# A change to a kernel

A Trainium2 kernel in Tile. Each change is traced through the code before it is run; then its result is given, and at the end why.

## The inputs

From the reference program:

~~~python
D_MODEL = 1024
BATCH = 1
SEQ = 1024
DEPTH = 2
GRID_W = 64
CTX_LEN = 256
Q_BLOCK = 128
ROPE_THETA = 10000.0
EPS = 1e-6
N_MOD = 6
MLA_HEADS = 8
MLA_NOPE = 64
MLA_ROPE = 32
MLA_V = 64
MLA_Q_RANK = 384
MLA_KV_RANK = 256
POOL_WINDOWS = (2, 4, 8, 16)
POOL_WIDTH = 512
POOL_GROUP = POOL_WIDTH // len(POOL_WINDOWS)
MIX0_IN = MLA_Q_RANK + MLA_KV_RANK + MLA_ROPE + POOL_WIDTH
MIX0_OUT = MLA_HEADS * MLA_V + POOL_WIDTH
GQA_HEADS = 8
GQA_KV_HEADS = 2
GQA_HEAD_DIM = 128
GQA_GROUP = GQA_HEADS // GQA_KV_HEADS
GQA_Q_W = GQA_HEADS * GQA_HEAD_DIM
GQA_KV_W = GQA_KV_HEADS * GQA_HEAD_DIM
D_FF = 2816
CONV_W = 3
N_EVEN = (DEPTH + 1) // 2
N_ODD = DEPTH // 2
kernel_name = 'hybrid_mla_pool_gqa_convffn_dit'
_drawn_inputs = setup_inputs
def setup_inputs(seed: int = 0) -> dict:
    key = jax.random.key(seed)
    ks = iter(jax.random.split(key, 32))
    D = D_MODEL
    def normal(shape, scale=1.0):
        return jax.random.normal(next(ks), shape, jnp.float32) * scale
    def gain(shape):
        return 1.0 + 0.05 * normal(shape)
    return {
        'x': normal((BATCH, SEQ, D)),
        'c': normal((BATCH, D)),
        'ctx': normal((BATCH, CTX_LEN, D)),
        'c_ctx': normal((D,)),
        'w_mod': normal((DEPTH, D, N_MOD * D), D ** -0.5),
        'b_mod': normal((DEPTH, N_MOD * D), 0.02),
        'mix0_w_in': normal((N_EVEN, D, MIX0_IN), D ** -0.5),
        'mla_g_q': gain((N_EVEN, MLA_Q_RANK)),
        'mla_w_uq': normal((N_EVEN, MLA_Q_RANK, MLA_HEADS * (MLA_NOPE + MLA_ROPE)), MLA_Q_RANK ** -0.5),
        'mla_g_kv': gain((N_EVEN, MLA_KV_RANK)),
        'mla_w_uk': normal((N_EVEN, MLA_KV_RANK, MLA_HEADS * MLA_NOPE), MLA_KV_RANK ** -0.5),
        'mla_w_uv': normal((N_EVEN, MLA_KV_RANK, MLA_HEADS * MLA_V), MLA_KV_RANK ** -0.5),
        'pool_w': normal((N_EVEN, len(POOL_WINDOWS), POOL_GROUP, POOL_GROUP), POOL_GROUP ** -0.5),
        'pool_scale': gain((N_EVEN, POOL_WIDTH)),
        'mix0_w_out': normal((N_EVEN, MIX0_OUT, D), MIX0_OUT ** -0.5),
        'gqa_w_in': normal((N_ODD, D, GQA_Q_W + 2 * GQA_KV_W), D ** -0.5),
        'gqa_g_q': gain((N_ODD, GQA_HEAD_DIM)),
        'gqa_g_k': gain((N_ODD, GQA_HEAD_DIM)),
        'gqa_w_out': normal((N_ODD, GQA_Q_W, D), GQA_Q_W ** -0.5),
        'ffn_w_up': normal((DEPTH, D, 2 * D_FF), D ** -0.5),
        'ffn_conv_w': normal((DEPTH, CONV_W, D_FF), CONV_W ** -0.5),
        'ffn_conv_b': normal((DEPTH, D_FF), 0.02),
        'ffn_w_down': normal((DEPTH, D_FF, D), D_FF ** -0.5),
        'g_final': gain((D,)),
    }
def setup_inputs(seed=0):
    import zlib
    import numpy as np
    out = dict(_drawn_inputs(seed))
    spreads = {}
    factors = {'ctx': 3.414,
     'mla_g_q': 8.0,
     'mla_g_kv': 5.288,
     'gqa_g_q': 8.0,
     'gqa_g_k': 8.0,
     'ffn_conv_b': 5.111}
    for name, (base, spread) in spreads.items():
        noise = np.random.default_rng([zlib.crc32(name.encode()), seed]).standard_normal(out[name].shape)
        drawn = base * np.exp(spread * noise) if base else spread * noise
        out[name] = __import__('jax').numpy.asarray(drawn.astype(out[name].dtype))
    for name, factor in factors.items():
        out[name] = (out[name] * factor).astype(out[name].dtype)
    return out
~~~

## The kernel

This version passes the check below. Parts that the changes do not touch are left out, as marked.

~~~python
from itertools import cycle, repeat
import numpy as np
import concourse.bass as bass
import concourse.tile as tile
from concourse import mybir
F32 = mybir.dt.float32
F32R = mybir.dt.float32r
BF16 = mybir.dt.bfloat16
AF = mybir.ActivationFunctionType
ALU = mybir.AluOpType
AX = mybir.AxisListType
PSUM = bass.MemoryType.PSUM
# ... lines 13 to 34 left out
def backbone(tc, a):
    nc = tc.nc
    V, S, P, PE, dma = nc.vector, nc.scalar, nc.gpsimd, nc.tensor, nc.sync
    live = []
    def pool(name, bufs, side, space=None):
# ... lines 40 to 71 left out
    def wload(src, n=1024, p=None, tag="w", bufs=2, halves=True):
# ... lines 73 to 75 left out
        def split(act=False, later=False, small=None):
            hi, lo = [p.tile([128, 1024], F32R, name=f"w{z}", tag=tag + z if halves else tag, bufs=bufs) for z in "hl"]
            if small is not None:
                small += small_split(hi, lo, raw, n)
                return hi, lo
            def low(eng=V):
                eng.tensor_sub(lo[:, :n], raw[:, :n], f32(hi[:, :n]))
                return hi, lo
            if act:
                S.copy(hi[:, :n], raw[:, :n])
            else:
                P.tensor_scalar(out=hi[:, :n], in0=raw[:, :n], scalar1=1.0, scalar2=0.0, op0=ALU.mult, op1=ALU.add)
            return low if later else low()
        return split
# ... lines 90 to 116 left out
    def newton(v, ss, n, width, tmp, dst):
# ... lines 118 to 121 left out
        def rest():
            V.tensor_mul(ln, dst, dst)
            V.scalar_tensor_tensor(out=v, in0=ln, scalar=-0.5, in1=v, op0=ALU.mult, op1=ALU.mult)
            V.scalar_tensor_tensor(out=dst, in0=v, scalar=1.5, in1=dst, op0=ALU.add, op1=ALU.mult)
        return rest
    def add_squares(xs, n, tmp, eng=None, acc=None):
        for j, x in enumerate(xs):
# ... lines 129 to 131 left out
            else:
                sq = tmp("y", n)
                S.activation(sq, x, AF.Square)
                (eng or (V if j >= len(xs) - 2 else P)).tensor_add(acc, acc, sq)
        return acc
    def squares(xs, n, tmp, eng=None, acc=None):
# ... lines 138 to 142 left out
    def total(sq, n, psb):
        _, hi, lo = sq
# ... lines 145 to 148 left out
    def rms_of(sq, n, width, tmp, psb, dst):
        newton(sq[0], total(sq, n, psb), n, width, tmp, dst)()
# ... lines 151 to 160 left out
    def modulate1(k, x, r, n, m, first, tmp, dst, pool=True, tag=None):
# ... lines 162 to 206 left out
    def mod_cols(l, n, k, whos, wm=None, spare="y"):
        i = n * 8 + k
        wm = wm or mod_load(l, n, k)
        for j, w in enumerate(whos):
            if j == len(whos) - 1:
                out = wm
            else:
                out = tmp.p.tile([128, D], BF16, name="junk", tag=spare, bufs=tmp.bufs[spare])
# ... lines 215 to 225 left out
        c0, n = CH[c]
# ... lines 227 to 260 left out
    tmp = Tmp(xp, x=2, y=2, z=2, hi=2, lo=2, r=2, mrow=1)
# ... lines 262 to 267 left out
    def split(mt):
        if mt in win and callable(win[mt]):
            win[mt] = win[mt](mt not in (4, 5, 6))
# ... lines 271 to 277 left out
        c0, n = CH[c]
# ... lines 279 to 292 left out
        c0, n = CH[c]
# ... lines 294 to 363 left out
    sq = squares(xin[0], 512, tmp, V)
    t0 = mod_rows(g00)
    r = tmp("r", 512)
    rms_of(sq, 512, D, tmp, psb, r)
# ... lines 368 to 372 left out
    split(4)
    split(5)
# ... lines 375 to 392 left out
    split(6)
# ... lines 394 to 421 left out
    tmp = Tmp(tp, x=3, y=2, hi=2, lo=2, r=1)
# ... lines 423 to 432 left out
    class LowRank:
        def __init__(self, mts, width, gcol, c):
            self.mts, self.width, self.gcol, self.c, self.n = mts, width, gcol, c, CH[c][1]
            self.xs = [raw_of(mt, c) for mt in mts]
            self.sq = squares(self.xs, self.n, tmp, V)
        def sum(self):
            self.ss = total(self.sq, self.n, psb)
        def root(self):
            self.r = tmp("r", self.n)
            self.rest = newton(self.sq[0], self.ss, self.n, self.width, tmp, self.r)
        def apply(self):
            self.rest()
# ... lines 445 to 450 left out
    def rope_eo(e, o, c, dst, rows, keep, eng=P):
        c0, n = CH[c]
# ... lines 453 to 463 left out
        def rest():
            ps = [[t[:rows] for t in tmp.pair(n)] for _ in res]
            for r, (hi, _) in zip(res, ps):
                S.copy(hi, r)
            for i, (r, (hi, lo)) in enumerate(zip(res, ps)):
                V.tensor_sub(lo, r, f32(hi))
                dma.dma_start(dst(i, 0), f32(hi[:keep]))
                dma.dma_start(dst(i, 1), f32(lo[:keep]))
        return rest
# ... lines 473 to 484 left out
        def out(self, c):
            c0, n = CH[c]
            sc = cols[:, PSC + self.g : PSC + self.g + 1]
            hi, lo = tmp.pair(n)
            S.activation(hi, self.b[c], AF.Identity, scale=sc)
            V.scalar_tensor_tensor(out=lo, in0=self.b[c], scalar=sc, in1=f32(hi), op0=ALU.mult, op1=ALU.subtract)
            dma.dma_start(d_po[self.g, 0, :, c0 : c0 + n], f32(hi))
            dma.dma_start(d_po[self.g, 1, :, c0 : c0 + n], f32(lo))
# ... lines 493 to 517 left out
    def window(mt):
# ... lines 519 to 531 left out
        def rest():
            for s0, n in ((PADL, NLAT), (PADC, NCTX)):
                V.tensor_mul(cur[:, s0 : s0 + 8], cur[:, s0 : s0 + 8], edge[:, mt, 0:8])
                V.tensor_mul(cur[:, s0 + n - 8 : s0 + n], cur[:, s0 + n - 8 : s0 + n], edge[:, mt, 8:16])
                V.scalar_tensor_tensor(
                    out=prow[:, s0 : s0 + n], in0=cur[:, s0 : s0 + n], scalar=1.0 / wd, in1=prow[:, s0 : s0 + n],
                    op0=ALU.mult, op1=ALU.subtract,
                )
        return rest
# ... lines 541 to 565 left out
    split(7)
# ... lines 567 to 572 left out
    k0.root()
    split(8)
# ... lines 575 to 579 left out
    k2.root()
# ... lines 581 to 584 left out
    k1.root()
# ... lines 586 to 589 left out
    split(9)
# ... lines 591 to 598 left out
    q0.root()
# ... lines 600 to 605 left out
    q2.root()
    q1.sum()
    b2 = mm_part(9, 2)
    split(3)
    q2.apply()
    q1.root()
# ... lines 612 to 623 left out
        c0, n = CH[c]
# ... lines 625 to 632 left out
    split(2)
# ... lines 634 to 658 left out
    split(1)
# ... lines 660 to 677 left out
    split(0)
# ... lines 679 to 750 left out
    class Attn:
# ... lines 752 to 756 left out
        def slot(self, scores=None):
# ... lines 758 to 776 left out
        def flush(self):
            while self.exps or self.early or self.units or self.late:
                self.slot()
# ... lines 780 to 896 left out
    at = Attn(ap, psS, lambda name: ap.tile([128, 512], F32R, name=name, tag=name, bufs=LATE + 1), prob)
# ... lines 898 to 909 left out
        c0, n = CH[c]
# ... lines 911 to 915 left out
    class Out:
# ... lines 917 to 923 left out
        def split(self, i, act=False, **kw):
            if i < len(self.jobs):
                self.w[i] = self.w[i](act, **kw)
# ... lines 927 to 938 left out
    for h in range(8):
        j, i = h // 2, h % 2
        if i == 0:
# ... lines 942 to 945 left out
            else:
                out0.load(0)
                at.fill += [lambda: None] * 4
                out0.split(0, small=at.fill)
        elif j < 3:
            at.fill += qk(j + 1, lambda: at.bank("T"))
        else:
            out0.load(1)
            out0.split(1, small=at.fill)
# ... lines 955 to 980 left out
    at.flush()
# ... lines 982 to 999 left out
        c0, n = CH[c]
# ... lines 1001 to 1022 left out
    tmp = Tmp(np_, x=3, y=2, z=1, hi=1, lo=1)
    H = {}
    KS = (0, 2, 1, 4, 3, 6, 5, 7)
    class Norm:
# ... lines 1027 to 1029 left out
        def add(self, eng=None, tile_of=None, lag=False):
            x = xs_of(self.c)[self.i]
            self.flush()
# ... lines 1033 to 1035 left out
            else:
                sq = (tile_of or tmp)("y", self.n)
                S.activation(sq, x, AF.Square)
                self.late.append(lambda e=eng or (V if self.i > 5 else P): e.tensor_add(self.acc, self.acc, sq))
                if not lag:
                    self.flush()
            self.i += 1
        def flush(self):
            while self.late:
                self.late.pop()()
        def split(self):
            self.flush()
            self.sq = (self.acc,) + tmp.pair(self.n)
            S.copy(self.sq[1], self.acc)
            V.tensor_sub(self.sq[2], self.acc, f32(self.sq[1]))
        def total(self):
            self.ss = total(self.sq, self.n, psb)
        def root(self):
            self.r = tmp("r", self.n)
            self.rest = newton(self.acc, self.ss, self.n, D, tmp, self.r)
# ... lines 1056 to 1060 left out
        def quick(self):
            s = {f"{x}{k}": f for k in range(8) for x, f in zip("abc", self.mod(k, k in (1, 3)))}
            for x in "a1 a0 b0 a2 c0 b2 a4 c2 b1 b4 a6 c4 c1 a3 b6 a5 c6 b5 a7 c5 b7 b3 c7 c3".split():
# ... lines 1064 to 1086 left out
    def ffn(l, chunks, mods, start, finish):
# ... lines 1088 to 1109 left out
        for f in range(NF):
# ... lines 1111 to 1165 left out
            if f == NF - 1:
                finish(gate, upper, conv, mix, lambda: down(f), product, lambda _, n: fp.tile([128, 1284], F32, name="sq", tag="g", bufs=2)[:, :n])
# ... lines 1168 to 1191 left out
    def windows(o, ends):
        def window(i, pair=None, *fs):
            if i < 15:
                o.split(i + 1, True, later=True)
# ... lines 1196 to 1213 left out
    def start0(gate, upper, conv, mix, down, load, up, mods, wm_tile, *_):
        o = out0
        n0, n2, n1 = [Norm(0, c, 3) for c in (0, 2, 1)]
# ... lines 1217 to 1228 left out
        for i in range(8):
            if i == 0:
                o.split(2, True)
                o.load(3)
                o.product(2)
            if i > 2:
                o.product(i)
                o.split(i + 1, True)
                o.load(i + 2)
            if i == 1:
                o.split(3, True)
# ... lines 1240 to 1249 left out
        n0.split()
# ... lines 1251 to 1255 left out
        n0.root()
        n2.split()
# ... lines 1258 to 1262 left out
        n0.rest()
        n2.root()
        ends.append(n2.rest)
# ... lines 1266 to 1283 left out
        n1.split()
        n2.mods(pool=False, ks=(6, 7))
# ... lines 1286 to 1288 left out
        n1.root()
        gate(2)
        upper(0)
        n1.rest()
# ... lines 1293 to 1307 left out
    def finish0(gate, upper, conv, mix, down, product, spare):
# ... lines 1309 to 1312 left out
        n0, n2, n1 = norms[0], norms[2], norms[1]
# ... lines 1314 to 1334 left out
        n0.split()
# ... lines 1336 to 1344 left out
        n0.root()
# ... lines 1346 to 1348 left out
        n0.rest()
# ... lines 1350 to 1352 left out
        n2.split()
# ... lines 1354 to 1372 left out
        c0, n = CH[c]
# ... lines 1374 to 1385 left out
        c0 = CH[c][0]
# ... lines 1387 to 1402 left out
    def split(eng=P):
        i = wnext.pop(0)
        win[i] = win[i](True, True)(eng)
        getw()
# ... lines 1407 to 1411 left out
    class Key:
        def __init__(self, g, c, b):
            self.g, self.c, self.b, self.n = g, c, b, CH[c][1]
            self.sq = squares([b], self.n, tmp)
        def stat(self):
            n = self.n
            ss, self.r = total(self.sq, n, psb), tmp("r", n)
            self.newton = newton(self.sq[0], ss, n, 128, tmp, self.r)
# ... lines 1420 to 1423 left out
        def rest(self):
            c0, n = CH[self.c]
            t = self.t
            self.newton()
            if self.c < 2:
                V.tensor_mul(t, t, self.r)
            else:
                V.scalar_tensor_tensor(out=t, in0=self.b, scalar=cols[:, G1K : G1K + 1], in1=self.r, op0=ALU.mult, op1=ALU.mult)
            S.copy(k1[self.g][0][:, c0 : c0 + n], t)
# ... lines 1433 to 1437 left out
    class Query:
        def __init__(self, h, c, b):
            self.h, self.c, self.b = h, c, b
            sq, (hi, lo) = tmp("y", 512), tmp.pair(512)
            S.activation(sq, b, AF.Square)
            S.copy(hi, sq)
            V.tensor_sub(lo, sq, f32(hi))
            self.sq = hi, lo
        def stat(self):
# ... lines 1447 to 1450 left out
            for z, x in enumerate(self.sq):
# ... lines 1452 to 1456 left out
        def rest(self):
            if self.h % 4 == 3:
                self.newton()
# ... lines 1460 to 1488 left out
    n2, n1 = norms[2], norms[1]
    bv = {}
    pending, old, later, due = [], None, [], 0
    def splits():
        nonlocal due
        for _ in range(due):
            split()
        due = 0
    def step(between=lambda: None):
# ... lines 1498 to 1501 left out
        if old:
            old.rest()
# ... lines 1504 to 1510 left out
    n2.root()
    n2.rest()
# ... lines 1513 to 1517 left out
    split(V)
    keep_values(range(4), bv)
    n1.split()
    split()
    jobs = [(8, 2), (9, 0), (9, 2), (0, 0), (8, 1), (9, 1)] + [(0, 1)] + [(h, c) for h in range(1, 8) for c in (0, 1)]
    for now, (mt, c) in enumerate(jobs):
# ... lines 1524 to 1533 left out
        if now == 0:
            keep_values((8, 9), bv)
            n1.total()
            n1.root()
            n1.rest()
# ... lines 1539 to 1554 left out
    old.rest()
# ... lines 1556 to 1562 left out
    at = Attn(ap, psS, half, lambda: ap.tile([128, T], F32, name="p", tag="p", bufs=5))
# ... lines 1564 to 1579 left out
    for h in range(8):
        g = h // 4
        for q0 in (0, 256, 512, 768):
            if q0 == 512:
                if h < 7:
                    at.fill += qsplit(h + 1)
                else:
                    out1.load(0)
                    out1.load(1)
                    out1.split(0, True)
# ... lines 1590 to 1606 left out
    at.flush()
    close_psS()
    close_ap()
    close_vp()
    close_keep()
    ps, close_ps = pool("pse", 1, None, PSUM)
    def start1(gate, upper, conv, mix, down, load, up, mods, wm_tile, load_ahead, ahead):
        o = out1
        n0, n1 = Norm(1, 0, 3), Norm(1, 1, 3)
        ends = []
        window = windows(o, ends)
        for i in range(8):
            o.product(i)
            o.split(i + 1, True)
            o.load(i + 2)
            o.update(i, 0)
            n0.add()
        n0.split()
        o.some(8, 1, psb, 0, 4)
        n0.total()
        o.some(8, 1, psb, 4, 4)
        window(8)
        n0.root()
        o.product(9)
        window(9, None, n1.add)
        n0.rest()
        last = lambda: n1.add(V)
        for i in range(10, 15):
            o.product(i)
            window(i, (n0, 2 * i - 20) if i < 14 else None, n1.add if i < 14 else last)
            if i > 12:
                load(0, i - 13)
        o.product(15)
        up(0, 0)
        window(15, None, last)
        gate(0, range(6))
        o.update(15, 1)
        last()
        n1.split()
        gate(0, range(6, 8))
        load_ahead()
        n1.total()
        up(0, 1)
        n1.root()
        upper(0)
        n1.rest()
        up(1, 0)
        load(1, 1)
        n1.quick()
        ahead(0)
        gate(1, n1.QUICK)
        mix(0)
        upper(1)
        down()
        up(1, 1)
        mix(1)
        regions[-1].__exit__(None, None, None)
    def psb(name="b"):
        return ps.tile([128, 512], F32, name=name, tag="b", bufs=8)
    np_, close_n = pool("n2", 1, "right")
    tmp = Tmp(np_, x=3, y=2, z=1, hi=2, lo=2, r=2)
    def finish1(gate, upper, conv, mix, down, product, spare):
        regions.append(tc.manual_schedule(engines=ENGINES))
        regions[-1].__enter__()
        down()
        gate(0)
        gate(1)
        conv(0)
        upper(0)
        upper(1)
        mix(0)
        conv(1)
        mix(1)
        tables("natural_log_exp_and_others", False)
        class Piece:
            def __init__(self, c0, n, pool):
                self.c0, self.n, self.pool, self.acc, self.late = c0, n, pool, tmp("x", n), []
                self.xs = [x[:, c0 : c0 + n] for x in xl]
            def step(self, d):
                product(None, d, self.c0, self.n)()
                self.flush()
# ... lines 1688 to 1694 stand in the diff
                while self.late:
                    self.late.pop()()
            def split(self):
                self.flush()
                self.hi, self.lo = tmp.pair(self.n)
                S.copy(self.hi, self.acc)
                V.tensor_sub(self.lo, self.acc, f32(self.hi))
            def root(self):
                self.r = tmp("r", self.n)
                self.rest = newton(self.acc, total((None, self.hi, self.lo), self.n, psb), self.n, D, tmp, self.r)
            def out(self, k):
                x, g = self.xs[k], cols[:, GFIN + k : GFIN + k + 1]
                if k % 2 == 0:
                    V.scalar_tensor_tensor(out=x, in0=x, scalar=g, in1=self.r, op0=ALU.mult, op1=ALU.mult)
                else:
                    S.activation(x, x, AF.Copy, scale=g)
                    P.tensor_mul(x, x, self.r)
                dma.dma_start(a["y"][k, :, self.c0 : self.c0 + self.n], x)
        p, q, r = Piece(0, 512, ()), Piece(512, 256, range(1, 7)), Piece(768, 256, range(1, 7))
        for d in range(8):
            p.step(d)
# ... lines 1716 to 1743 stand in the diff
    ffn(1, (0, 1), (), start1, finish1)
    while live:
        live.pop().__exit__(None, None, None)
def _tiles(w):
    k, m = w.shape
    return w.reshape(k // 128, 128, m // 128, 128).transpose(2, 1, 0, 3).reshape(m // 128, 128, k)
def _columns(v):
    return v.reshape(-1, 128).T
def _rope(dim):
    rows = NLAT // GRID_W
    r = np.repeat(np.arange(rows, dtype=np.float32), GRID_W)
    c = np.tile(np.arange(GRID_W, dtype=np.float32), rows)
    nf = dim // 4
    freq = np.float32(10000.0) ** (-np.arange(nf, dtype=np.float32) / np.float32(nf))
    ang = np.concatenate([r[:, None] * freq, c[:, None] * freq], axis=-1)
    return np.cos(ang).T, np.sin(ang).T
def layout(i):
    i = {k: np.asarray(v) for k, v in i.items()}
    r = {}
    r["xl"] = i["x"][0].T.reshape(8, 128, NLAT)
    r["xc"] = i["ctx"][0].T.reshape(8, 128, NCTX).transpose(1, 0, 2)
    r["cvec"] = np.stack([i["c"][0], i["c_ctx"]])
    r["ccol"] = r["cvec"].reshape(2, 8, 128).transpose(2, 1, 0)
    r["wmodn"] = i["w_mod"][0][:, : 2 * D].reshape(8, 128, 2, 2, 512).transpose(2, 3, 0, 1, 4)
    r["wmodg"] = i["w_mod"][0][:, 2 * D : 3 * D].reshape(1, 8, 128, D)
    r["wmod"] = i["w_mod"].transpose(0, 2, 1).reshape(2, 48, 128, D)
    r["bmod"] = i["b_mod"].reshape(2, 48, 128).transpose(2, 0, 1)
    w = i["mix0_w_in"][0]
    kr = w[:, 640:672]
    e, o = kr[:, 0::2], kr[:, 1::2]
    quad = [e, e, o, o]
    r["win0"] = _tiles(np.concatenate([w[:, 672:], w[:, 384:640], w[:, :384]] + quad + quad, axis=1))
    uq = i["mla_w_uq"][0].reshape(384, 8, 96)
    nope = _tiles(uq[:, :, :64].reshape(384, 512))
    uk = _tiles(i["mla_w_uk"][0])
    r["wqk"] = np.concatenate([nope, uk], axis=2)
    r["weo"] = np.concatenate([_tiles(uq[:, :, i::2].reshape(384, 128))[0] for i in (64, 65)], axis=1)
    r["wuv"] = i["mla_w_uv"][0].reshape(2, 128, 512).transpose(1, 0, 2).reshape(128, 1024)
    r["pw"] = i["pool_w"][0].transpose(1, 0, 2).reshape(128, 512)
    r["wout0"] = _tiles(i["mix0_w_out"][0])
    perm = np.concatenate([np.arange(0, 128, 2), np.arange(1, 128, 2)])
    w = i["gqa_w_in"][0]
    r["win1"] = _tiles(w[:, :1280].reshape(D, 10, 128)[:, :, perm].reshape(D, 1280))
    r["wv1"] = w[:, 1280:].reshape(2, 4, 128, 256).transpose(0, 2, 1, 3).reshape(2, 128, 1024)
    r["wout1"] = _tiles(i["gqa_w_out"][0])
    up = i["ffn_w_up"]
    r["wup"] = up.reshape(2, 8, 128, 2, NF, 128).transpose(0, 4, 3, 2, 1, 5).reshape(2, 2 * NF, 128, 1024)
    r["wdn"] = i["ffn_w_down"].reshape(2, NF, 128, D)
    conv = np.concatenate([i["ffn_conv_w"], i["ffn_conv_b"][:, None, :]], axis=1)
    r["convw"] = conv.reshape(2, 4, NF, 128).transpose(3, 0, 1, 2)
    r["cols"] = np.concatenate(
        [_columns(i["mla_g_q"][0]), _columns(i["mla_g_kv"][0]), _columns(i["pool_scale"][0]),
         _columns(i["gqa_g_q"][0][perm]), _columns(i["gqa_g_k"][0][perm]), _columns(i["g_final"])], axis=1)
    r["ident"] = np.eye(128, dtype=np.float32)
    edge = np.ones((4, 16), np.float32)
    for g, wd in enumerate(WINDOWS):
        t = np.arange(16)
        n = np.clip(t - wd // 2 + wd, 0, 16) - np.clip(t - wd // 2, 0, 16)
        edge[g, :8] = wd / np.minimum(wd, np.arange(8) + wd // 2)
        edge[g, 8:] = wd / np.minimum(wd, 8 - np.arange(8) + wd // 2)
    r["edge"] = np.broadcast_to(edge, (128, 4, 16))
    c, s = _rope(32)
    r["rt"] = np.stack([np.tile(c, (8, 1)), np.tile(s, (8, 1))], axis=1)
    c, s = _rope(128)
    r["rc"] = np.concatenate([c, c])
    r["rs"] = np.concatenate([s, -s])
    return {k: np.ascontiguousarray(v) for k, v in r.items()}
def build(arrays, extra=None):
    import concourse.bacc as bacc
    nc = bacc.Bacc("TRN2", target_bir_lowering=False, num_devices=1, dynamic_dma_scratch_size=1024)
    a = {k: nc.dram_tensor(f"in_{k}", v.shape, mybir.dt.from_np(v.dtype), kind="ExternalInput").ap() for k, v in arrays.items()}
    a["y"] = nc.dram_tensor("out_y", (8, 128, NLAT), F32, kind="ExternalOutput").ap()
    with tile.TileContext(nc) as tc:
        backbone(tc, a)
    return nc
def kernel(**inputs):
    from concourse.bass_utils import run_bass_kernel_spmd
    arrays = layout(inputs)
    nc = build(arrays)
    r = run_bass_kernel_spmd(nc, [{f"in_{k}": v for k, v in arrays.items()}], core_ids=[0])
    y = r.results[0]["out_y"]
    return np.ascontiguousarray(y.reshape(1, D, NLAT).transpose(0, 2, 1))
~~~

## The check

Each version is built for the chip and then run in the instruction-level simulator with its race detector on. The run must end, and the outputs must be finite and agree with the reference within bounds. A version can fail by a data race, a semaphore race, a deadlock, NaN or inf, wrong values, a read of memory that it has not written, or a refusal by the build. The simulator fills memory that was never written with NaN and refuses most reads of bytes that still belong to an earlier tile. Tile gives a tile its slot at its first write; tiles of one tag take their slots in the order in which the code first writes them, while other ready work may be reordered; a deadlock over slots is found when the kernel is built.

## Change 1, to the kernel above

~~~diff
--- before.py
+++ after.py
@@ -1688,7 +1688,7 @@
                 if d == 0:
                     S.activation(self.acc, self.xs[d], AF.Square)
                 else:
-                    sq = tmp("y", self.n)
+                    sq = spare("sq", self.n) if d % 2 else tmp("y", self.n)
                     S.activation(sq, self.xs[d], AF.Square)
                     self.late.append(lambda: (P if d in self.pool else V).tensor_add(self.acc, self.acc, sq))
             def flush(self):
@@ -1716,28 +1716,30 @@
         p.split()
         for d in range(8):
             q.step(d)
-            if d == 3:
+            if d == 5:
                 p.root()
-            if d == 5:
-                p.rest()
-        q.split()
+        p.rest()
+        q.flush()
         for d in range(8):
             r.step(d)
-            if d in (1, 2, 4, 6):
-                p.out((0, 1, 2, 3)[(1, 2, 4, 6).index(d)])
             if d == 3:
-                q.root()
-            if d == 5:
-                q.rest()
+                p.out(0)
+                q.split()
         r.split()
-        for k in range(4, 8):
+        q.root()
+        p.out(2)
+        r.root()
+        p.out(4)
+        q.rest()
+        for k in range(1, 8, 2):
             p.out(k)
-        for k in range(4):
+        q.out(0)
+        p.out(6)
+        r.rest()
+        for k in range(2, 8, 2):
             q.out(k)
-        r.root()
-        for k in range(4, 8):
+        for k in range(1, 8, 2):
             q.out(k)
-        r.rest()
         for k in range(8):
             r.out(k)
         regions[-1].__exit__(None, None, None)
~~~

### Trace

1. Inventory, in diff order.
 - Hunk 1, `Piece.step`: for odd `d` the square goes to `spare("sq", self.n)`, a `[128, 1284]` F32 tile of `fp`, tag `"g"`, bufs=2, sliced to n. For even `d` it stays in `tmp("y", n)`, bufs=2.
 - Hunk 2, `q` loop: `p.root()` moves from d=3 to d=5, and `p.rest()` moves behind the loop. `q.split()` becomes `q.flush()`. Tags `r`, `hi`, `lo` and the psb bank `b` are touched.
 - Hunk 2, `r` loop: only `p.out(0)` and `q.split()` remain, both at d=3.
 - Hunk 2, tail: `r.split`, `q.root`, `p.out(2)`, `r.root`, `p.out(4)`, `q.rest`, p.out(1,3,5,7), `q.out(0)`, `p.out(6)`, `r.rest`, the remaining q outs, the r outs.

2. Hunk 1: is `sq` written before it is read, under one name? `S.activation(sq, self.xs[d], AF.Square)` writes columns 0..n-1 (512 for p, 256 for q and r). The deferred `tensor_add(self.acc, self.acc, sq)` reads the same slice. The slice is an SBUF F32 operand, legal on S, V and P. `late` is popped in the next `step` or `split`, and each call of `step` has its own `d` and `sq`, so the lambda captures the right ones. No unwritten byte is read.

3. Hunk 1, slots of `g`: are both slots free? Run by hand for p: d=1 takes one g slot and its add is flushed in step 2; d=3 takes the other; d=5 needs the d=1 tile, already added; d=7 likewise. Tag `y` gets d=2,4,6 with the same spacing. Any earlier `g` holders come from work traced before (`conv(1)`, `mix(1)`, `down`), whose bodies are left out. Nothing printed in the tail keeps a `g` tile alive past its own add.

4. Does the final add of q survive? After q's d=7 a lambda is pending, and `q.flush()` runs it before the r loop. `q.split()` at r's d=3 calls `flush` again on an empty list, then copies `self.acc` to `hi`. The accumulator is complete by then; `self.late` belongs to each Piece, so r's steps add nothing to q.

5. Tags `hi`/`lo`, two each: pairs are taken at p.split, q.split and r.split. The third needs p's pair released. Its last reader is `total((None, self.hi, self.lo), ...)` inside `p.root()`, at q's d=5, which is before `r.split()`. That closes. Tag `x`, three bufs, holds acc of p, q and r: exactly three, unchanged.

6. Tag `r`, with `tmp = Tmp(np_, x=3, y=2, z=1, hi=2, lo=2, r=2)`: two slots. `root` does `self.r = tmp("r", self.n)` and hands it to `newton(...)` as `dst`. The top of `newton` is left out, but the start of its `rest` is printed: `V.tensor_mul(ln, dst, dst)`. It reads dst, so dst is first written in the `root` half. Slots are therefore claimed by `p.root`, `q.root`, `r.root` in that order.

7. When does each r tile die? `p.r` is read by `p.rest` and by every `p.out(k)`: even k in `V.scalar_tensor_tensor(... in1=self.r ...)`, odd k in `P.tensor_mul(x, x, self.r)`. In the old order all eight p.out calls precede `r.root()`, so p.r is free when the third tile is first written, and q.r holds the other slot. The old count at that point: q.r and r.r, two tiles, fits.

8. The new count at `r.root()`: p.out(0) and p.out(2) have been traced; p.out(4), p.out(1,3,5,7) and p.out(6) have not. q.r is not even finished: `q.rest()` and all q.out follow. Live: p.r, q.r and the wanted r.r, three tiles against two slots. So the first write of r.r must wait for the last reader of p.r, which is later in the text.

9. Can the later readers run past the waiting write? The tail lies inside `regions.append(tc.manual_schedule(engines=ENGINES))`, entered at the start of `finish1` and left after the last `r.out`. That puts the engines' instructions in the written order; the list ENGINES itself is left out. The Trainium skill page on PSUM states that the ScalarE, VectorE and GpSimdE queues are strict FIFO, so an instruction waiting at the head of one holds all behind it.

10. Which engine makes that first write, and does it matter? That line is left out, so take each in turn.
 - On S: the `S.activation(x, x, AF.Copy, scale=g)` of p.out(1) stands behind it. `P.tensor_mul` of p.out(1) needs that activation and reads p.r, so p.r is never released.
 - On V: p.out(4) and p.out(6) on V read p.r and stand behind it.
 - On P: the tensor_mul of p.out(1) reads p.r and stands behind it.
 Every choice closes the cycle: r.r waits for p.r's release, and p.r's release waits for the engine held by r.r. The other slot gives no way out: q.r is read by `q.out(0)` on V and by the odd q outs through S and P, all traced later as well.

11. Could tag order save it by giving r.r its slot late? Tiles of one tag are first written in code order; r.r is already the third, and nothing lets it be placed over a live tile. Reordering ready work would have to carry p.out and q.out instructions ahead of `r.root` on the same engine, which a manually scheduled region does not do.

12. Remaining places, briefly. `ln` in `newton` is a tile whose tag is not printed; `r.root()` now also precedes `q.rest()`, which uses q's `ln`. With the tag unseen this stays open and is not needed. PSUM `b` has eight bufs, and the moved `total` calls use a few. The set of output calls is complete: p 0,2,4,1,3,5,7,6; q 0,2,4,6,1,3,5,7; r 0..7, each once. Values would be right if the order could run.

13. Weighing. The reordering is arithmetically sound and the spare squares are ordered by their adds. The fault is the slot demand on tag `r`: three simultaneous lives, bufs=2, with the releases written behind the claim, whichever engine writes it. The forecast is a slot deadlock, found while the kernel is built. The remaining doubt is how strictly the region fixes the order.

Verdict before the run: it deadlocks (chance of passing: 6 in 100).

### Result

The version deadlocked.

~~~text
DeadlockException: Deadlock detected!
Tile r_26301 (needed by I-26308, InstActivation from kernel.py::121) is waiting for a slot of tag 'r' (without tag= or offset=, a tile's tag is its name) of pool 'n2' (bufs=2); all of that tag's slots are held by r_26161, r_26291.
If the tiles on a line above must be live at the same time, raise bufs= for their tag or give some of them another tag.
  line 1824, in kernel: nc = build(arrays)
  line 1818, in build: with tile.TileContext(nc) as tc:
~~~

## Trying a fix

Step 8 found this fault: tile r_26301 is the third `self.r`, claimed by `r.root()`, and holders r_26161 and r_26291 are those of p and q, filling bufs=2. Step 10's case S applies, since I-26308 is an InstActivation.

~~~diff
--- before.py
+++ after.py
@@ -1729,5 +1729,4 @@
         q.root()
         p.out(2)
-        r.root()
         p.out(4)
         q.rest()
@@ -1736,4 +1735,5 @@
         q.out(0)
         p.out(6)
+        r.root()
         r.rest()
         for k in range(2, 8, 2):
~~~

With `r.root()` behind `p.out(6)`, all eight readers of p's tile stand before the third claim, so only q's and r's tiles of tag `r` are live: two against two. The squares had their slots before the reported wait. `q.rest()` now precedes `r.root()`, which also ends the open overlap of two `ln` tiles. No space is added, and each output still follows its own rest. A fault hidden in left-out lines is the small remaining risk. Chance of passing: 95 in 100.

The patched version passed the check.

The run confirms that `r.root()` behind `p.out(6)` cures the slot deadlock; the patched version was not run on a chip. The patch gives up writing r's root ahead of `q.rest()`, `q.out(0)` and six p outs. The forecast's "all eight readers of p's tile" is false: `p.rest()` reads it too, earlier. Its words on `ln` rest on left-out lines. Another place to mend is `r=2`, if space allows; that is untested.

## Why change 1 failed

The deciding rule, from the message: a tile waits until a slot of its tag is free. In a fixed-order region the claim must therefore not stand ahead of the releases that it needs, or of work that they need, on the engine that waits. Before the change all eight p outs came before `r.root()`, so two slots sufficed.

On a chip. The build stops while the instructions are being ordered, so no program exists and nothing reaches a chip.

The trace in hindsight. Steps 7, 8 and 10 decided it, and they hold. A recount agrees: at `r.root()` two of eight p outs and none of the q outs have been issued. The message settles the open choice in step 10: the first write is an activation, so the ScalarE branch applies. Steps 9 and 11 rested on unprinted ENGINES and on a guess that the region keeps written order; the result agrees with them. The open doubt of step 12 about the tag of `ln` is not settled by the message. The patched version has the same odd-`d` spare squares, so that part of the change was not the cause.

To carry over. When calls in a fixed-order region are moved, count for each tag the tiles whose last access is still to be written at the point of the next first write. The count must be below bufs, or that write has to wait. A claim written ahead of the readers that would free its slot can deadlock through the engine that waits.
